# A change to a kernel

A Trainium2 kernel in Tile. Each change is traced through the code before it is run; then its result is given, and at the end why.

## The inputs

From the reference program:

~~~python
D_MODEL = 2048
BATCH = 1
SEQ = 256
DEPTH = 1
MEM_LEN = 256
MIX_W = D_MODEL
LRU_W = MIX_W // 4
LRU_BLOCKS = 4
LRU_CONV = 4
LRU_C = 8.0
ML_W = 3 * MIX_W // 8
ML_HEADS = 4
ML_DH = ML_W // ML_HEADS
ML_QKV_BLOCK = 4
ML_CONV = 4
ML_CHUNK = 128
MO_W = MIX_W - LRU_W - ML_W
MO_HEADS = 6
MO_DH = MO_W // MO_HEADS
MOBA_BLOCK = 256
MOBA_TOPK = 3
MOBA_Q_CHUNK = 16
XA_HEADS = 4
XA_DH = 128
XA_W = XA_HEADS * XA_DH
RMS_EPS = 1e-6
LN_EPS = 1e-5
NEG_INF = -1e30
SPLIT_SIZES = (LRU_W, LRU_W, ML_W, ML_W, ML_W, ML_HEADS, ML_HEADS, MO_W, MO_W, MO_W, MO_W)
IN_COLS = sum(SPLIT_SIZES)
SPLIT_POINTS = tuple(int(v) for v in np.cumsum(SPLIT_SIZES)[:-1])
kernel_name = "hybrid_lru_mlstm_moba_block"
~~~

The reference program's inputs, by name, type and shape:

~~~text
x: float32 [1, 256, 2048]
mem: float32 [1, 256, 2048]
mix_norm_g: float32 [1, 2048]
w_in: float32 [1, 2048, 6408]
lru_conv_w: float32 [1, 4, 512]
lru_conv_b: float32 [1, 512]
lru_wa: float32 [1, 4, 128, 128]
lru_ba: float32 [1, 512]
lru_wx: float32 [1, 4, 128, 128]
lru_bx: float32 [1, 512]
lru_lambda: float32 [1, 512]
ml_conv_w: float32 [1, 4, 768]
ml_conv_b: float32 [1, 768]
ml_wq: float32 [1, 192, 4, 4]
ml_wk: float32 [1, 192, 4, 4]
ml_wv: float32 [1, 192, 4, 4]
ml_bi: float32 [1, 4]
ml_bf: float32 [1, 4]
ml_norm_g: float32 [1, 768]
w_out: float32 [1, 2048, 2048]
xa_norm_g: float32 [1, 2048]
mem_norm_g: float32 [1, 2048]
xa_wq: float32 [1, 2048, 512]
xa_wkv: float32 [1, 2048, 1024]
xa_wo: float32 [1, 512, 2048]
final_norm_g: float32 [2048]
~~~

## The kernel

This version passes the check below. Parts that the changes do not touch are left out, as marked.

~~~python
from collections import deque
from contextlib import ExitStack
import concourse.bass as bass
import concourse.tile as tile
from concourse import mybir
from concourse._compat import with_exitstack
from concourse.masks import make_identity
F32 = mybir.dt.float32
F32R = mybir.dt.float32r
AF = mybir.ActivationFunctionType
OP = mybir.AluOpType
AX = mybir.AxisListType
PSUM = bass.MemoryType.PSUM
T = 256
D = 2048
NK = D // 128
ML_DH = 192
RMS_EPS = 1e-6
LN_EPS = 1e-5
SLOPES = [0.25, 0.0625, 0.015625, 0.00390625, 0.5, 0.125]
DH_SCALE = 128 ** -0.5
ML_SCALE = ML_DH ** -0.5
O_LX, O_LZ, O_U, O_O, O_Z, O_IF, O_Q, O_K, O_V, O_MZ = (
    0, 512, 1024, 1792, 2560, 3328, 3336, 4104, 4872, 5640)
def _cols(*starts):
    return [(s, 128) for s in starts]
def _t(off, *tiles):
    return [off + 128 * i for i in tiles]
GROUPS = [
# ... lines 30 to 61 left out
VEC = [("mix_g", 16), ("xa_g", 16), ("mem_g", 16), ("cw", 16), ("cb", 4), ("ba", 4), ("bx", 4),
       ("lam", 4), ("mcw", 24), ("mcb", 6), ("ng", 6), ("wq", 24), ("wk", 96), ("wv", 24), ("bif", 8)]
VO = {}
# ... lines 65 to 68 left out
NV = _n
def _chunks():
    out, off = [], 0
    for g, (name, mat, kind, act, cols) in enumerate(GROUPS):
        n = sum(c for _, c in cols)
        nk = 4 if mat == "xa_wo" else NK
        kc = 4 if n <= 256 else 2
        for j in range(nk // kc):
            out.append((g, j, kc, n, off))
            off += kc * 128 * n
    return out, off
CHUNKS, WS_SIZE = _chunks()
@with_exitstack
def kernel_body(ctx: ExitStack, tc: tile.TileContext, xT, memT, x, mem, ws, vec_d, lw_d, fg_d, out):
    nc = tc.nc
    V, S, P, G = nc.vector, nc.scalar, nc.tensor, nc.gpsimd
    cst = ctx.enter_context(tc.tile_pool(name="cst", bufs=1))
    acts = ctx.enter_context(tc.tile_pool(name="acts", bufs=8))
    wraw = ctx.enter_context(tc.tile_pool(name="wraw", bufs=4))
    whl = ctx.enter_context(tc.tile_pool(name="whl", bufs=6))
    wk = ctx.enter_context(tc.tile_pool(name="wk", bufs=1))
    bdp = ctx.enter_context(tc.tile_pool(name="bdp", bufs=2))
    sm = ctx.enter_context(tc.tile_pool(name="sm", bufs=1))
    selp = ctx.enter_context(tc.tile_pool(name="selp", bufs=1))
    accp = ctx.enter_context(tc.tile_pool(name="accp", bufs=4, space=PSUM))
    psp = ctx.enter_context(tc.tile_pool(name="psp", bufs=4, space=PSUM))
    ctx.enter_context(tc.manual_schedule())
    RAW_BUFS, SPLIT_AHEAD, WARM = 4, 4, 4
    nps = [0]
    def ps():
        nps[0] += 1
        return psp.tile([128, 512], F32, tag="ps", name=f"ps{nps[0]}")
    def big(tag, *shape):
        n = 1
        for s in shape:
            n *= s
        t = wk.tile([128, 1556], F32, tag=f"w{tag}", name=f"w{tag}")
        v = t[:, :n]
        if len(shape) == 2:
            v = v.rearrange("p (a b) -> p a b", a=shape[0])
        elif len(shape) == 3:
            v = v.rearrange("p (a b c) -> p a b c", a=shape[0], b=shape[1])
        return v
    def small(name, *shape):
        t = sm.tile([128, *shape], F32, name=name, tag=name)
        return t
    def tt(out, a, b, op):
        V.tensor_tensor(out, a, b, op)
    def stt(out, a, s, b, op0, op1):
        V.scalar_tensor_tensor(out, a, s, b, op0=op0, op1=op1)
    raw, hi_w, lo_w = {}, {}, {}
    vec = cst.tile([128, NV], F32, name="vec")
    def vc(name, i, n=1):
        return vec[:, VO[name] + i:VO[name] + i + n]
    def load(i, part=(0, 1)):
# ... lines 124 to 126 left out
        if i not in raw:
            raw[i] = wraw.tile([128, 1024], F32, tag="raw", name=f"raw{i}")
# ... lines 129 to 136 left out
    def split(i, part=(0, 1)):
# ... lines 138 to 143 left out
        else:
            h = whl.tile([128, 1024], F32R, tag="wh", name=f"wh{i}")
            l = whl.tile([128, 1024], F32R, tag="wl", name=f"wl{i}")
# ... lines 147 to 164 left out
    def act_pair(which, j):
        a = acts.tile([128, 2, 2, 256], F32R, tag="y" if which in "ym" else "x", name=f"a_{which}{j}")
        act_all[which][j] = a
        act_hi[which][j], act_lo[which][j] = a[:, :, 0, :], a[:, :, 1, :]
        return act_hi[which][j], act_lo[which][j]
    staged = {}
    def stage_load(which, src, j, part=(0, 2)):
        k0, k1 = part
        if j % 3 == 0 and k0 == 0:
            staged["big"] = big({"x": (5, 6, 7), "m": (5, 6, 9)}[which][j // 3], 3, 2, 256)
        t = staged["big"][:, j % 3]
        staged[which, j] = t
        nc.sync.dma_start(t[:, k0:k1], src[:, 2 * j + k0:2 * j + k1, :])
    def stage_split(which, gname, j, part=(0, 2)):
        t = staged[which, j]
        h, l = act_pair(which, j) if part[0] == 0 else (act_hi[which][j], act_lo[which][j])
        for kk in range(*part):
            gk = vc(gname, 2 * j + kk)
            if which == "x" and j < 1:
                V.tensor_scalar(h[:, kk, :], t[:, kk, :], gk, None, op0=OP.mult)
            else:
                S.activation(h[:, kk, :], t[:, kk, :], AF.Copy, scale=gk)
            stt(l[:, kk, :], t[:, kk, :], gk, h[:, kk, :].bitcast(F32), OP.mult, OP.subtract)
    def split_pair(which, j, src):
        h, l = act_pair(which, j)
        src = src.rearrange("p (a b) -> p a b", a=2)
        S.activation(h, src, AF.Copy)
        tt(l, src, h.bitcast(F32), OP.subtract)
    acc = {}
    def mm(i):
# ... lines 195 to 197 left out
        if j == 0:
            acc[g] = [accp.tile([128, 512], F32, tag="acc", name=f"acc_{name}{b}") for b in range(2)]
        a = acc[g]
        for kk in range(kc):
# ... lines 202 to 204 left out
            if kind == "C":
                both = act_all[act][k // 2][:, k % 2, :, :].rearrange("p a b -> p (a b)")
                for m in range(2):
                    sl = slice(kk * n + m * 128, kk * n + m * 128 + 128)
                    P.matmul(a[m], h[:, sl], both, start=first, stop=False, skip_group_check=True)
                    P.matmul(a[m][:, :256], l[:, sl], xh, start=False, stop=last, skip_group_check=True)
            elif kind == "W":
                mv_h, mv_l = xh, xl
                for m in range(n // 128):
                    o = a[m // 2][:, (m % 2) * 256:(m % 2) * 256 + 256]
                    sl = slice(kk * n + m * 128, kk * n + m * 128 + 128)
                    P.matmul(o, h[:, sl], mv_h, start=first and m % 2 == 0, stop=False, skip_group_check=True)
                    P.matmul(o, h[:, sl], mv_l, start=False, stop=False, skip_group_check=True)
                    if i:
                        P.matmul(o, l[:, sl], mv_h, start=False, stop=last, skip_group_check=True)
                for m in range(n // 128 if i == 0 else 0):
                    o = a[m // 2][:, (m % 2) * 256:(m % 2) * 256 + 256]
                    sl = slice(kk * n + m * 128, kk * n + m * 128 + 128)
                    P.matmul(o, l[:, sl], mv_h, start=False, stop=False, skip_group_check=True)
            else:
                mh, ml = h[:, kk * n:kk * n + n], l[:, kk * n:kk * n + n]
                for t in range(2):
                    if name == "cv" and j == 7:
                        continue
                    o = a[t][:, :n]
                    sl = slice(t * 128, t * 128 + 128)
                    P.matmul(o, xh[:, sl], mh, start=first, stop=False)
                    P.matmul(o, xh[:, sl], ml, start=False, stop=False)
                    P.matmul(o, xl[:, sl], mh, start=False, stop=last)
        if name == "cv" and j == 7:
            for t in range(2):
                for kk in range(2):
                    sl = slice(t * 128, t * 128 + 128)
                    xh, xl = act_hi[act][7][:, kk, sl], act_lo[act][7][:, kk, sl]
                    P.matmul(a[t], xh, h[:, kk * n:kk * n + n], start=False, stop=False)
                    P.matmul(a[t], xh, l[:, kk * n:kk * n + n], start=False, stop=False)
                    P.matmul(a[t], xl, h[:, kk * n:kk * n + n], start=False, stop=kk == 1)
    warm = small("warm", 2)
    V.memset(warm, 0.0)
    S.activation(warm, warm, AF.Copy)
    stage_load("x", xT, 0, (0, 1))
    nc.scalar.dma_start(vec[:, :16], vec_d[:, :16])
# ... lines 247 to 253 left out
    ones = cst.tile([128, 256], F32, name="ones")
    V.memset(ones, 1.0)
    p = ps()
    for _ in range(WARM):
        P.matmul(p[:, :256], ones[:, :128], ones, start=True, stop=True)
    ident = cst.tile([128, 128], F32, name="ident")
    make_identity(nc, ident)
    lw = big(9, 8, 128)
    def iota_dist(tile_ap, base):
        n = tile_ap.shape[-1]
        G.iota(tile_ap, pattern=[[-1, n]], base=base, channel_multiplier=1, allow_small_or_imprecise_dtypes=True)
        G.affine_select(tile_ap, tile_ap, pattern=[[-1, n]], compare_op=OP.is_ge, fill=1e32, base=base,
                        channel_multiplier=1)
    dmask = cst.tile([128, 32, 4], F32, name="dmask")
    bd = {}
    def expand(name, blk):
        t = bdp.tile([128, 6, 128], F32, name=f"bd_{name}", tag="bd")
        bd[name] = t
        for c in range(6):
            G.tensor_tensor(t[:, c, :].rearrange("p (b o) -> p b o", o=4), dmask,
                            blk(c)[:, None, :].to_broadcast([128, 32, 4]), OP.mult)
    def late_consts():
        G.memset(dmask, 1.0)
        G.affine_select(dmask, dmask, pattern=[[-4, 32], [0, 4]], compare_op=OP.is_ge, fill=0.0, base=0,
                        channel_multiplier=1)
        G.affine_select(dmask, dmask, pattern=[[4, 32], [0, 4]], compare_op=OP.is_ge, fill=0.0, base=3,
                        channel_multiplier=-1)
        qk, tmp = small("wqk", 6, 4), small("wqk_t", 6, 4)
        wq = vc("wq", 0, 24).rearrange("p (c o) -> p c o", o=4)
        wk_ = vc("wk", 0, 96).rearrange("p (c d o) -> p c d o", d=4, o=4)
        for o in range(4):
            dst = tmp if o else qk
            G.tensor_tensor(dst, wk_[:, :, :, o], wq[:, :, o:o + 1].to_broadcast([128, 6, 4]), OP.mult)
            if o:
                G.tensor_tensor(qk, qk, tmp, OP.add)
        expand("qk", lambda c: qk[:, c, :])
        expand("v", lambda c: vc("wv", 4 * c, 4))
    half = small("half", 8)
    V.memset(half, -0.5)
    def rstd_of(out_t, ssq, n, eps):
        V.tensor_scalar(out_t, ssq, 1.0 / n, eps, op0=OP.mult, op1=OP.add)
        w = out_t.shape[-1]
        G.tensor_tensor(out_t, out_t, half[:, :w], OP.pow)
    def log1p(out_t, e, name):
        n = e.shape[-1]
        s, q, s2 = small(name + "_s", n), small(name + "_q", n), small(name + "_s2", n)
        V.tensor_scalar(q, e, 2.0, None, op0=OP.add)
        V.reciprocal(q, q)
        tt(s, e, q, OP.mult)
        tt(s2, s, s, OP.mult)
        V.tensor_scalar(q, s2, 1.0 / 15.0, None, op0=OP.mult)
        for c in (13, 11, 9, 7, 5, 3):
            stt(q, q, 1.0 / c, s2, OP.add, OP.mult)
        stt(q, q, 1.0, s, OP.add, OP.mult)
        V.tensor_scalar(out_t, q, 2.0, None, op0=OP.mult)
    sp8, nsp8 = small("sp8", 4), small("nsp8", 4)
    def softplus_lam():
        lam = vc("lam", 0, 4)
        e, m = small("sp_e", 4), small("sp_m", 4)
        stt(e, lam, -1.0, lam, OP.mult, OP.max)
        S.activation(e, e, AF.Exp, scale=-1.0)
        log1p(sp8, e, "sp")
        V.tensor_scalar(m, lam, -1.0, 0.0, op0=OP.mult, op1=OP.max)
        tt(sp8, sp8, m, OP.add)
        V.tensor_scalar(sp8, sp8, 8.0, None, op0=OP.mult)
        V.tensor_scalar(nsp8, sp8, -1.0, None, op0=OP.mult)
    rstd = {}
    rrow = {}
    sq = {}
    def square(which, j):
        t = staged[which, j]
        if j == 0:
            sq[which] = small("mask", 512)
            S.activation(sq[which], t.rearrange("p a b -> p (a b)"), AF.Square)
        else:
            q = small("yt", 512)
            S.activation(q, t.rearrange("p a b -> p (a b)"), AF.Square)
            G.tensor_tensor(sq[which], sq[which], q, OP.add)
        if j == 7:
            G.tensor_tensor(sq[which][:, :256], sq[which][:, :256], sq[which][:, 256:], OP.add)
    ssqx = small("ssqx", 2, 2)
    xrow = {}
    def xrow_load(i):
        xrow[i] = big(i + 1, 1024)
        t, c = i // 2, i % 2 * 1024
        nc.sync.dma_start(xrow[i], x[t * 128:t * 128 + 128, c:c + 1024])
    def xrow_square(i):
        S.activation(xrow[i], xrow[i], AF.Square, accum_out=ssqx[:, i // 2, i % 2:i % 2 + 1])
    def stats(which):
        r = small(f"rstd_{which}", 2)
        rstd[which] = r
        if which == "x":
            V.reduce_sum(r, ssqx, axis=AX.X)
            rstd_of(r, r, D, RMS_EPS)
        else:
            p = ps()
            for t in range(2):
                P.matmul(p[:, t:t + 1], sq[which][:, t * 128:t * 128 + 128], ones[:, 0:1], start=True, stop=True)
            rstd_of(r, p[:, 0:2], D, RMS_EPS)
        d = small("yt", 512)[:, :256].rearrange("p (a b) -> p a b", a=2)
        for t in range(2):
            V.tensor_scalar(d[:, t, :], ident, r[:, t:t + 1], None, op0=OP.mult)
        yield
        p = ps()
        P.matmul(p[:, :256], ones[:, :128], d.rearrange("p a b -> p (a b)"), start=True, stop=True)
        rr = small("rrow", 256)
        rrow[which] = rr
        S.activation(rr, p[:, :256], AF.Copy)
    def rb(which):
        return rrow[which][:, None, :].to_broadcast([128, 2, 256])
    def bank(a, b):
        return a[b].rearrange("p (a b) -> p a b", a=2)
    def fold(dst, a, which=None):
        e = small("ev", 2, 256)
        for m in range(2):
            S.activation(e[:, m, :], a[m][:, 256:], AF.Copy)
            tt(e[:, m, :] if which else dst[:, m, :], a[m][:, :256], e[:, m, :], OP.add)
        if which:
            G.tensor_tensor(dst, e, rb(which), OP.mult)
    L = {}
    def lru_evac(a):
        xp = big(1, 4, 259)
        L["xp"] = xp
        V.memset(xp[:, :, 0:3], 0.0)
        for b in range(2):
            tt(xp[:, 2 * b:2 * b + 2, 3:259], bank(a, b), rb("x"), OP.mult)
        yield
    def lru_core():
        xp = L["xp"]
        xc = big(2, 4, 256)
        for c in range(4):
            S.activation(xc[:, c, :], xp[:, c, 0:256], AF.Identity, scale=vc("cw", 4 * c), bias=vc("cb", c))
            for j in range(1, 4):
                stt(xc[:, c, :], xp[:, c, j:j + 256], vc("cw", 4 * c + j), xc[:, c, :], OP.mult, OP.add)
            yield
        r, ig = big(3, 4, 256), big(4, 4, 256)
        for c in range(4):
            p = ps()
            P.matmul(p[:, :256], lw[:, c, :], xc[:, c, :], start=True, stop=True)
            P.matmul(p[:, 256:], lw[:, 4 + c, :], xc[:, c, :], start=True, stop=True)
            S.activation(r[:, c, :], p[:, :256], AF.Sigmoid, bias=vc("ba", c))
            S.activation(ig[:, c, :], p[:, 256:], AF.Sigmoid, bias=vc("bx", c))
            if c % 2:
                yield
        aa, th = big(5, 4, 256), big(6, 4, 256)
        for c in range(4):
            S.activation(aa[:, c, :], r[:, c, :], AF.Exp, scale=nsp8[:, c:c + 1])
            S.activation(th[:, c, :], r[:, c, :], AF.Tanh, scale=sp8[:, c:c + 1])
            if c % 2:
                yield
        tt(r, aa, aa, OP.mult)
        yield
        stt(th, r, 1.0, th, OP.add, OP.mult)
        yield
        S.activation(th, th, AF.Sqrt)
        tt(ig, ig, xc, OP.mult)
        yield
        tt(ig, th, ig, OP.mult)
        yield
        for c in range(4):
            V.tensor_tensor_scan(r[:, c, :], aa[:, c, :], ig[:, c, :], 0.0, op0=OP.mult, op1=OP.add)
        L["h"] = r
        yield
    def lru_z(a, c):
        if c == 0:
            L["sz"] = big(1, 4, 256)
        dst = L["sz"][:, c:c + 2, :]
        fold(dst, a, "x")
        yield HARD
        S.activation(dst, dst, AF.Silu)
        yield
    def lru_y():
        for j in range(2):
            yt = small("yt", 512)
            tt(yt, L["h"][:, 2 * j:2 * j + 2, :].rearrange("p a b -> p (a b)"),
               L["sz"][:, 2 * j:2 * j + 2, :].rearrange("p a b -> p (a b)"), OP.mult)
            split_pair("y", j, yt)
            yield
    M = {}
    def u_evac(a, c):
        if c == 0:
            M["u"] = big(7, 6, 259)
            V.memset(M["u"][:, :, 0:3], 0.0)
        if c < 4:
            tt(M["u"][:, c:c + 2, 3:259], bank(a, c // 2), rb("x"), OP.mult)
        else:
            fold(M["u"][:, c:c + 2, 3:259], a, "x")
        yield
    def ml_conv():
        u, uc = M["u"], big(8, 6, 256)
        M["uc"] = uc
        for c in range(6):
            S.activation(uc[:, c, :], u[:, c, 0:256], AF.Identity, scale=vc("mcw", 4 * c), bias=vc("mcb", c))
            for j in range(1, 4):
                stt(uc[:, c, :], u[:, c, j:j + 256], vc("mcw", 4 * c + j), uc[:, c, :], OP.mult, OP.add)
            yield
        for c in range(0, 6, 2):
            S.activation(uc[:, c:c + 2, :], uc[:, c:c + 2, :], AF.Silu)
        yield HARD
        yield HARD
    def o_evac(a, part):
        if part == 0:
            M["o"] = big(9, 2, 768)
            M["if"] = small("if", 2, 8)
            for t in range(2):
                stt(M["if"][:, t, :], a[t][:, 384:392], rstd["x"][:, t:t + 1], vc("bif", 0, 8), OP.mult, OP.add)
        for t in range(2):
            S.activation(M["o"][:, t, part * 384:part * 384 + 384], a[t][:, :384], AF.Sigmoid,
                         scale=rstd["x"][:, t:t + 1])
        yield
    def ml_gates():
# ... lines 465 to 468 left out
        lf3 = lf.rearrange("p (a b) -> p a b", a=2)
        stt(e3, f, -1.0, f, OP.mult, OP.max)
        S.activation(e, e, AF.Exp, scale=-1.0)
        log1p(lf, e, "lf")
        stt(lf3, f, 0.0, lf3, OP.min, OP.subtract)
        cmask = small("mask", 512)[:, :384]
        M["mask"] = cmask
        G.memset(cmask, 0.0)
        for sl, n in ((slice(0, 256), 256), (slice(256, 384), 128)):
            G.affine_select(cmask[:, sl], cmask[:, sl], pattern=[[1, n]], compare_op=OP.is_ge, fill=-1e30, base=0,
                            channel_multiplier=-1)
        w = big(6, 4, 256)[:4]
        sel = selp.tile([128, 4, 128], F32R, name="sel")
        ones_r = ones[:, :128]
        M["sel"] = sel
        for h in range(4):
            G.affine_select(sel[:, h, :], ones_r, pattern=[[0, 128]], compare_op=OP.is_equal, fill=0.0,
                            base=-h, channel_multiplier=1)
        nrow = [selp.tile([128, 256], F32R, name=f"nrow{i}") for i in range(2)]
        for r in nrow:
            G.memset(r.bitcast(F32), 0.0)
        M["nrow"] = nrow
        yield HARD
        yield HARD
        p = ps()
        for t in range(2):
            P.transpose(p[:4, t * 128:t * 128 + 128], lf3[:, t, :], ident)
            P.transpose(p[:4, 256 + t * 128:256 + t * 128 + 128], iff[:, t, 0:4], ident)
        cb, av, cm, ncm = (w[:, i, :] for i in range(4))
        V.tensor_tensor_scan(cb, ones[:4, :], p[:4, 0:256], 0.0, op0=OP.mult, op1=OP.add)
        tt(av, p[:4, 256:512], cb, OP.subtract)
        V.tensor_tensor_scan(cm, ones[:4, :], av, 0.0, op0=OP.mult, op1=OP.max)
        V.tensor_scalar(ncm, cm, -1.0, None, op0=OP.mult)
        tt(cb, ncm, cb, OP.subtract)
        nh, nl = (r[:4, :] for r in M["nrow"])
        V.tensor_copy(nh, ncm)
        tt(nl, ncm, nh.bitcast(F32), OP.subtract)
        yield HARD
        p = ps()
        for t in range(2):
            P.transpose(p[:, t * 8:t * 8 + 4], av[:, t * 128:t * 128 + 128], ident[:4, :4])
            P.transpose(p[:, t * 8 + 4:t * 8 + 8], cb[:, t * 128:t * 128 + 128], ident[:4, :4])
        p3 = p[:, :16].rearrange("p (a b) -> p a b", a=2)
        acol, enb = small("acol", 2, 4), small("enb", 2, 4)
        V.tensor_copy(acol, p3[:, :, 0:4])
        S.activation(enb, p3[:, :, 4:8], AF.Exp)
        M["acol"], M["enb"] = acol, enb
        yield HARD
    def ml_qkv():
        u, uc = M["u"], M["uc"]
        qT, v = big(2, 4, 256), big(4, 2, 4, 193)
        M["q"], M["v"] = qT, v
        qh = selp.tile([128, 4, 256], F32, name="qh")
        M["qh"] = qh
        for i in range(4):
            G.memset(qh[64 - 64 * (i % 2):128 - 64 * (i % 2), i, :], 0.0)
        V.memset(v[:, :, :, 192:193], 1.0)
        for c in range(0, 6, 2):
            p = ps()
            for cc in range(2):
                P.matmul(p[:, cc * 256:cc * 256 + 256], bd["qk"][:, c + cc, :], uc[:, c + cc, :], start=True, stop=True)
            for cc in range(2):
                pc = p[:, cc * 256:cc * 256 + 256]
                if c + cc in (1, 4):
                    for i in range(2):
                        r = slice(64 * i, 64 * i + 64)
                        S.activation(M["qh"][r, (c + cc) // 3 * 2 + i, :], pc[r], AF.Copy, scale=ML_SCALE)
                else:
                    S.activation(qT[:, FULL.index(c + cc), :], pc, AF.Copy, scale=ML_SCALE)
            yield
        for t in range(2):
            for hp in range(2):
                p = ps()
                for c in range(3):
                    P.matmul(p[:, c * 128:c * 128 + 128], u[:, 3 * hp + c, 3 + t * 128:3 + t * 128 + 128],
                             bd["v"][:, 3 * hp + c, :], start=True, stop=True)
                S.activation(v[:, t, 2 * hp:2 * hp + 2, 0:192], p[:, :384].rearrange("p (a b) -> p a b", a=2), AF.Copy)
            yield
    FULL = [0, 2, 3, 5]
    HALF = [1, 1, 4, 4]
    def ml_heads():
        qT, qh, kT, v = M["q"], M["qh"], M["uc"], M["v"]
        acol, cmask = M["acol"], M["mask"]
        hh = big(3, 2, 768)
        M["h"] = hh
        E, Sp, PT, ND = {}, {}, {}, {}
        def scores(h):
            pn = ps()
            for i in range(2):
                P.matmul(pn[:, :256], M["sel"][:, h, :], M["nrow"][i], start=i == 0, stop=i == 1)
            e = small(f"mo_l{h % 3}", 384)
            E[h] = e
            stt(e[:, :256], pn[:, :256], acol[:, 0, h:h + 1], cmask[:, :256], OP.add, OP.add)
            stt(e[:, 256:], pn[:, 128:256], acol[:, 1, h:h + 1], cmask[:, 256:], OP.add, OP.add)
            S.activation(e, e, AF.Exp)
            p = ps()
            f, hf = FULL[h], HALF[h]
            for sl, s0, j0 in ((slice(0, 256), 0, 0), (slice(256, 384), 128, 128)):
                P.matmul(p[:, sl], kT[:, f, s0:s0 + 128], qT[:, h, j0:256], start=True, stop=False)
                P.matmul(p[:, sl], kT[:, hf, s0:s0 + 128], qh[:, h, j0:256], start=False, stop=True)
            tt(e, p[:, :384], e, OP.mult)
        def values(h):
            e = E[h]
            for t in range(2):
                if h % 2 == 0:
                    ND[t] = ps()
                o = ND[t][:, (h % 2) * 193:(h % 2) * 193 + 193]
                P.matmul(o, e[:, t * 128:t * 128 + 128], v[:, 0, h, :], start=True, stop=t == 0)
                if t:
                    P.matmul(o, e[:, 256:384], v[:, 1, h, :], start=False, stop=True)
        def outputs(hp):
            for t in range(2):
                nd = ND[t][:, :386].rearrange("p (a b) -> p a b", a=2)
                rd = small("ml_rd", 2)
                tt(rd, nd[:, :, 192], M["enb"][:, t, 2 * hp:2 * hp + 2], OP.max)
                stt(rd, nd[:, :, 192], -1.0, rd, OP.mult, OP.max)
                V.reciprocal(rd, rd)
                for hh_ in range(2):
                    h = 2 * hp + hh_
                    sl = slice(h * 192, h * 192 + 192)
                    stt(hh[:, t, sl], nd[:, hh_, 0:192], rd[:, hh_:hh_ + 1], M["o"][:, t, sl], OP.mult, OP.mult)
        for n in range(6):
            if n < 4:
# ... lines 592 to 599 left out
    def ml_norm():
        hh = M["h"]
        mv, rs = small("ml_mv", 8, 2), small("ml_rs", 8)
        for t in range(2):
# ... lines 604 to 607 left out
            yield
        V.tensor_scalar(rs, mv[:, :, 1], LN_EPS, None, op0=OP.add)
        G.tensor_tensor(rs, rs, half[:, :8], OP.pow)
        yield
        for t in range(2):
            for h in range(4):
                sl = slice(h * 192, h * 192 + 192)
                i = 4 * t + h
                V.tensor_scalar(hh[:, t, sl], hh[:, t, sl], mv[:, i, 0:1], rs[:, i:i + 1], op0=OP.subtract, op1=OP.mult)
            yield
    def gate_z(group, a):
        if group == "z0":
            M["sz"] = big(6, 2, 768)
            parts = [(0, 512, M["sz"], 0)]
        elif group == "z1":
            B["sz"] = big(2, 2, 768)
            parts = [(0, 256, M["sz"], 512), (256, 512, B["sz"], 0)]
        else:
            parts = [(0, 512, B["sz"], 256)]
        for t in range(2):
            for c0, c1, dst, d0 in parts:
                S.activation(dst[:, t, d0:d0 + c1 - c0], a[t][:, c0:c1], AF.Silu, scale=rstd["x"][:, t:t + 1])
        yield
    def to_channels(src, c):
        p = ps()
        for cc in range(2):
            for t in range(2):
                P.transpose(p[:, cc * 256 + t * 128:cc * 256 + t * 128 + 128],
                            src[:, t, (c + cc) * 128:(c + cc) * 128 + 128], ident)
        return p
    def ml_y():
        hh, sz = M["h"], M["sz"]
        for t in range(2):
            tt(hh[:, t, :], hh[:, t, :], sz[:, t, :], OP.mult)
        yield
        for j in range(3):
            p = to_channels(hh, 2 * j)
            h, l = act_pair("y", 2 + j)
            for cc in range(2):
                sl = slice(cc * 256, cc * 256 + 256)
                ng = vc("ng", 2 * j + cc)
                S.activation(h[:, cc, :], p[:, sl], AF.Copy, scale=ng)
                stt(l[:, cc, :], p[:, sl], ng, h[:, cc, :].bitcast(F32), OP.mult, OP.subtract)
            yield
    B = {}
    def qk_evac(which, tag, a, c):
        if c == 0:
            B[which] = big(tag, 6, 256)
        fold(B[which][:, c:c + 2, :], a, "x")
        yield
    def v_evac(a, part):
        if part == 0:
            B["v"] = big(9, 2, 768)
        for t in range(2):
            S.activation(B["v"][:, t, part * 384:part * 384 + 384], a[t][:, :384], AF.Copy, scale=rstd["x"][:, t:t + 1])
        yield
    def mo_heads():
# ... lines 665 to 667 left out
        iota_dist(dist[:, 128:], 128)
        o = big(1, 2, 768)
        B["o"] = o
        Lg, PT, RS = {}, {}, {}
        def scores(h):
            p = ps()
            P.matmul(p[:, 0:128], q[:, h, 0:128], k[:, h, 0:128], start=True, stop=True)
            P.matmul(p[:, 128:384], q[:, h, 128:256], k[:, h, :], start=True, stop=True)
            l = small(f"mo_l{h % 3}", 384)
            Lg[h] = l
            stt(l, dist, -SLOPES[h] / DH_SCALE, p[:, :384], OP.mult, OP.add)
            mx, sm_ = small(f"mo_mx{h % 3}", 2), small(f"mo_sm{h}", 2)
            V.reduce_max(mx[:, 0:1], l[:, 0:128], axis=AX.X)
            V.reduce_max(mx[:, 1:2], l[:, 128:384], axis=AX.X)
            V.tensor_scalar(mx, mx, -DH_SCALE, None, op0=OP.mult)
            for t, sl in ((0, slice(0, 128)), (1, slice(128, 384))):
                S.activation(l[:, sl], l[:, sl], AF.Exp, scale=DH_SCALE, bias=mx[:, t:t + 1], accum_out=sm_[:, t:t + 1])
            V.reciprocal(sm_, sm_)
            RS[h] = sm_
        def transposes(h):
            l = Lg[h]
            p = ps()
            for i in range(3):
                P.transpose(p[:, i * 128:i * 128 + 128], l[:, i * 128:i * 128 + 128], ident)
            pt = small(f"mo_p{h % 3}", 384)
            PT[h] = pt
            S.activation(pt, p[:, :384], AF.Copy)
        def values(h):
            pt = PT[h]
            p = ps()
            vs = slice(h * 128, h * 128 + 128)
            P.matmul(p[:, 0:128], pt[:, 0:128], v[:, 0, vs], start=True, stop=True)
            P.matmul(p[:, 128:256], pt[:, 128:256], v[:, 0, vs], start=True, stop=False)
            P.matmul(p[:, 128:256], pt[:, 256:384], v[:, 1, vs], start=False, stop=True)
            for t in range(2):
                S.activation(o[:, t, vs], p[:, t * 128:t * 128 + 128], AF.Copy, scale=RS[h][:, t:t + 1])
        for n in range(10):
            if n >= 4:
# ... lines 706 to 711 left out
    def mo_y(j0, j1):
        o, sl = B["o"], slice(256 * j0, 256 * j1)
        for t in range(2):
            tt(o[:, t, sl], o[:, t, sl], B["sz"][:, t, sl], OP.mult)
        yield
        for j in range(j0, j1):
            split_pair("y", 5 + j, to_channels(o, 2 * j))
            yield
    X1 = {}
    XT_TAGS = (3, 4, 7, 8)
    ssq1 = small("ssq1", 2, 4)
    def x1_load(g):
        X1[g] = big(XT_TAGS[g], 2, 512)
        nc.sync.dma_start(X1[g], bass.AP(tensor=x.tensor, offset=x.offset + g * 512,
                                         ap=[[D, 128], [128 * D, 2], [1, 512]]))
        yield
    def x1_evac(a, g):
        t1 = X1[g]
        for t in range(2):
            tt(t1[:, t, :], a[t], t1[:, t, :], OP.add)
            junk = small("yt", 512)
            S.activation(junk, t1[:, t, :], AF.Square, accum_out=ssq1[:, t, g:g + 1])
        yield
        for j in range(2):
            p = ps()
            for kk in range(2):
                for t in range(2):
                    P.transpose(p[:, kk * 256 + t * 128:kk * 256 + t * 128 + 128],
                                t1[:, t, (2 * j + kk) * 128:(2 * j + kk) * 128 + 128], ident)
            split_pair("h", 2 * g + j, p)
            yield
    def x1_rstd():
        r = small("rstd_1", 2)
        rstd["1"] = r
        V.reduce_sum(r, ssq1, axis=AX.X)
        rstd_of(r, r, D, RMS_EPS)
        yield
    C = {}
    def ck_evac(a, c):
        if c == 0:
            C["k"] = big(1, 4, 256)
        fold(C["k"][:, c:c + 2, :], a, "m")
        yield
    def cq_evac(a, c):
        if c == 0:
            C["q"] = big(2, 4, 256)
        qT = C["q"]
        fold(qT[:, c:c + 2, :], a)
        if c == 0:
            yield
            return
        sc, nsc = small("ca_sc", 2), small("ca_nsc", 2)
        V.tensor_scalar(sc, rstd["1"], DH_SCALE, None, op0=OP.mult)
        V.tensor_scalar(nsc, rstd["1"], -DH_SCALE, None, op0=OP.mult)
        yield
        pr = [big(6, 4, 256), big(9, 4, 256)]
        for t in range(2):
            mx, sm_ = small(f"ca_mx{t}", 4), small(f"ca_sm{t}", 4)
            for hp in range(2):
                p = ps()
                for hh_ in range(2):
                    h = 2 * hp + hh_
                    P.matmul(p[:, hh_ * 256:hh_ * 256 + 256], qT[:, h, t * 128:t * 128 + 128], C["k"][:, h, :],
                             start=True, stop=True)
                V.reduce_max(mx[:, 2 * hp:2 * hp + 2], p.rearrange("p (a b) -> p a b", a=2), axis=AX.X)
                V.tensor_scalar(mx[:, 2 * hp:2 * hp + 2], mx[:, 2 * hp:2 * hp + 2], nsc[:, t:t + 1], None, op0=OP.mult)
                for hh_ in range(2):
                    h = 2 * hp + hh_
                    S.activation(pr[t][:, h, :], p[:, hh_ * 256:hh_ * 256 + 256], AF.Exp, scale=sc[:, t:t + 1],
                                 bias=mx[:, h:h + 1], accum_out=sm_[:, h:h + 1])
            V.reciprocal(sm_, sm_)
            for h in range(4):
                V.tensor_scalar(pr[t][:, h, :], pr[t][:, h, :], sm_[:, h:h + 1], None, op0=OP.mult)
            yield
        C["pT"] = [big(2, 4, 2, 128), big(5, 4, 2, 128)]
        for t in range(2):
            for hp in range(2):
                p = ps()
                for i in range(4):
                    h, m = 2 * hp + i // 2, i % 2
                    P.transpose(p[:, i * 128:i * 128 + 128], pr[t][:, h, m * 128:m * 128 + 128], ident)
                S.activation(C["pT"][t][:, 2 * hp:2 * hp + 2, :, :].rearrange("p a b c -> p (a b c)"), p, AF.Copy)
            yield
    def c_pair(t):
        a = acts.tile([128, 2, 2, 256], F32R, tag="x", name=f"a_c{t}")
        return a[:, 0, :, :], a[:, 1, :, :]
    def cv_out(a):
        v = [wk.tile([128, 512], F32, tag=f"w{i}", name=f"cv{i}") for i in (6, 1)]
        S.activation(v[0], a[0], AF.Copy, scale=rstd["m"][:, 0:1])
        V.tensor_scalar(v[1], a[1], rstd["m"][:, 1:2], None, op0=OP.mult)
        C["oh"], C["ol"] = [], []
        pv = [ps(), ps()]
        for t in range(2):
            for h in range(4):
                P.matmul(pv[t][:, h * 128:h * 128 + 128], v[0][:, h * 128:h * 128 + 128], C["pT"][t][:, h, 0, :],
                         start=h == 0, stop=False, skip_group_check=True)
        for t in range(2):
            p = pv[t]
            for h in range(4):
                P.matmul(p[:, h * 128:h * 128 + 128], v[1][:, h * 128:h * 128 + 128], C["pT"][t][:, h, 1, :],
                         start=False, stop=True, skip_group_check=True)
            oh, ol = (v.rearrange("p a b -> p (a b)") for v in c_pair(t))
            S.activation(oh, p, AF.Copy)
            tt(ol, p, oh.bitcast(F32), OP.subtract)
            C["oh"].append(oh)
            C["ol"].append(ol)
    ssq2 = small("ssq2", 2, 5)
    fgt = []
    XG = {}
    def fg_load(tags):
        for i, tag in enumerate(tags):
            t = big(tag, 1024)
            fgt.append(t)
            nc.sync.dma_start(t, bass.AP(tensor=fg_d.tensor, offset=fg_d.offset + i * 1024, ap=[[0, 128], [1, 1024]]))
    def wo_unit(first, g, t, parts=1):
        w = 512 // parts
        xg = acts.tile([128, 2, 2, 256], F32, tag="y", name=f"xg{g}{t}")
        xg = xg.rearrange("p a b c -> p (a b c)")[:, :512]
        XG[g, t] = xg
        for c in range(parts):
            p = ps()[:, :w]
            for h in range(4):
                i = first + 2 * g + h // 2
                hw, lw_ = hi_w[i], lo_w[i]
                sl, n = slice(h * 128, h * 128 + 128), (h % 2) * 512 + c * w
                P.matmul(p, C["oh"][t][:, sl], hw[:, n:n + w], start=h == 0, stop=False)
                P.matmul(p, C["oh"][t][:, sl], lw_[:, n:n + w], start=False, stop=False)
                P.matmul(p, C["ol"][t][:, sl], hw[:, n:n + w], start=False, stop=h == 3)
            cs = slice(c * w, c * w + w)
            x1 = X1[g][:, t, cs]
            tt(x1, p, x1, OP.add)
            S.activation(p, x1, AF.Square, accum_out=ssq2[:, t, g + c:g + c + 1])
            if g == 3 and c == parts - 1:
                part = small(f"rstd_2{t}", 1)
                V.reduce_sum(part, ssq2[:, t, 0:g + c], axis=AX.X)
                V.tensor_scalar(part, part, 1.0 / D, RMS_EPS, op0=OP.mult, op1=OP.add)
                rstd[f"2{t}"] = part
            gc = (g % 2) * 512 + c * w
            tt(xg[:, cs], x1, fgt[g // 2][:, gc:gc + w], OP.mult)
    def final(t):
        r = rstd[f"2{t}"]
        stt(r, ssq2[:, t, 3 + t:4 + t], 1.0 / D, r, OP.mult, OP.add)
        G.tensor_tensor(r, r, half[:, :1], OP.pow)
        for g in range(4):
            x1 = XG[g, t]
            if g % 2:
                S.activation(x1, x1, AF.Copy, scale=r)
                nc.sync.dma_start(out[t * 128:t * 128 + 128, g * 512:g * 512 + 512], x1)
            else:
                V.tensor_scalar(x1, x1, r, None, op0=OP.mult)
                nc.sync.dma_start(out[t * 128:t * 128 + 128, g * 512:g * 512 + 512], x1)
    queue = deque()
    def bg(*gens):
        queue.extend(gens)
    def urgent(*gens):
        for g in reversed(gens):
            queue.appendleft(g)
    HARD = True
    def step(n=1):
        while queue and n > 0:
            try:
                if next(queue[0]):
                    return
                n -= 1
            except StopIteration:
                queue.popleft()
    def drain():
        while queue:
            step()
    def idle(n):
        for _ in range(n):
            yield
    def mem_stats():
        for j in range(10):
            if j < 8:
                stage_load("m", memT, j)
            if j >= 2:
                square("m", j - 2)
            yield
        yield from idle(2)
        yield from stats("m")
    def call(f, *args):
        f(*args)
        return
        yield
    def done(name, a):
# ... lines 898 to 940 left out
        elif name.startswith("cq"):
            urgent(cq_evac(a, int(name[2])))
        elif name == "cv":
            C["acc"] = a
    first_wo = next(i for i, c in enumerate(CHUNKS) if GROUPS[c[0]][0] == "wo0")
    NS = first_wo
# ... lines 947 to 955 left out
    for i in range(NS):
        while nsx < 8 and nsx <= i + 2:
            stage_split("x", "mix_g", nsx)
            nsx += 1
# ... lines 960 to 999 left out
def kernel(**inputs):
# ... lines 1001 to 1005 left out
    def tok_t(m):
        return np.ascontiguousarray(m.T.reshape(NK, 128, T).transpose(1, 0, 2))
# ... lines 1008 to 1015 left out
    def col(v):
        return v.reshape(-1, 128).T
    def taps(w):
        return w.T.reshape(-1, 128, 4).transpose(1, 0, 2).reshape(128, -1)
    def blocks(w):
        return w.reshape(6, 128, 4).transpose(1, 0, 2).reshape(128, 24)
    vec = np.concatenate([
# ... lines 1023 to 1028 left out
        np.tile(np.concatenate([a["ml_bi"][0], a["ml_bf"][0]])[None, :], (128, 1))], axis=1)
# ... lines 1030 to 1034 left out
    aps = [nc.dram_tensor(k, v.shape, F32, kind="ExternalInput").ap() for k, v in arrays.items()]
    out = nc.dram_tensor("out", (T, D), F32, kind="ExternalOutput").ap()
# ... lines 1037 to 1041 left out
~~~

## The check

Each version is built for the chip and then run in the instruction-level simulator with its race detector on. The run must end, and the outputs must be finite and agree with the reference within bounds. A version can fail by a data race, a semaphore race, a deadlock, NaN or inf, wrong values, a read of memory that it has not written, or a refusal by the build. The simulator fills memory that was never written with NaN and refuses most reads of bytes that still belong to an earlier tile. Tile gives a tile its slot at its first write; tiles of one tag take their slots in the order in which the code first writes them, while other ready work may be reordered; a deadlock over slots is found when the kernel is built. The race detector takes semaphore waits and drains, with what follows from them, as order. Queue order serves between TensorE's matmuls and transposes, except in the row-tile case below; on another engine it does not order a compute instruction's write after an earlier compute instruction's read, whatever the distance. It also counts as data races, when nothing orders them, two engines on one PSUM bank and 32-partition quadrant, reads included; two matmuls from different row tiles of one tiling mode into one bank and quadrant; and two Pool instructions in which different Q7 cores both read or both write the same 16 partitions, the cores being counted from each operand's start partition. A wait on an engine's compute instruction covers its earlier compute instructions. Most reads of SBUF or PSUM bytes last written under another tensor's name are refused, padding included.

## Change 1, to the kernel above

~~~diff
--- before.py
+++ after.py
@@ -370,6 +370,15 @@
             tt(e[:, m, :] if which else dst[:, m, :], a[m][:, :256], e[:, m, :], OP.add)
         if which:
             G.tensor_tensor(dst, e, rb(which), OP.mult)
+    def halves(h, l, a, which=None):
+        e = small("ev", 2, 256)
+        for m in range(2):
+            S.activation(e[:, m, :], a[m][:, 256:], AF.Copy)
+            tt(e[:, m, :], a[m][:, :256], e[:, m, :], OP.add)
+        if which:
+            G.tensor_tensor(e, e, rb(which), OP.mult)
+        S.activation(h, e, AF.Copy)
+        tt(l, e, h.bitcast(F32), OP.subtract)
     L = {}
     def lru_evac(a):
         xp = big(1, 4, 259)
@@ -518,7 +527,7 @@
         u, uc = M["u"], M["uc"]
         qT, v = big(2, 4, 256), big(4, 2, 4, 193)
         M["q"], M["v"] = qT, v
-        qh = selp.tile([128, 4, 256], F32, name="qh")
+        qh = selp.tile([128, 4, 256], F32, tag="qh", name="qh")
         M["qh"] = qh
         for i in range(4):
             G.memset(qh[64 - 64 * (i % 2):128 - 64 * (i % 2), i, :], 0.0)
@@ -749,14 +758,15 @@
     C = {}
     def ck_evac(a, c):
         if c == 0:
-            C["k"] = big(1, 4, 256)
-        fold(C["k"][:, c:c + 2, :], a, "m")
+            C["kl"], C["kh"] = big(1, 4, 256).bitcast(F32R), big(5, 4, 256).bitcast(F32R)
+        halves(C["kh"][:, c:c + 2, :], C["kl"][:, c:c + 2, :], a, "m")
         yield
     def cq_evac(a, c):
         if c == 0:
-            C["q"] = big(2, 4, 256)
-        qT = C["q"]
-        fold(qT[:, c:c + 2, :], a)
+            C["ql"] = big(2, 4, 256).bitcast(F32R)
+            C["qh"] = selp.tile([128, 4, 256], F32R, tag="qh", name="cqh")
+        qh, ql, kh, kl = C["qh"], C["ql"], C["kh"], C["kl"]
+        halves(qh[:, c:c + 2, :], ql[:, c:c + 2, :], a)
         if c == 0:
             yield
             return
@@ -771,8 +781,10 @@
                 p = ps()
                 for hh_ in range(2):
                     h = 2 * hp + hh_
-                    P.matmul(p[:, hh_ * 256:hh_ * 256 + 256], qT[:, h, t * 128:t * 128 + 128], C["k"][:, h, :],
-                             start=True, stop=True)
+                    o, sl = p[:, hh_ * 256:hh_ * 256 + 256], slice(t * 128, t * 128 + 128)
+                    P.matmul(o, qh[:, h, sl], kh[:, h, :], start=hh_ == 0, stop=False, skip_group_check=True)
+                    P.matmul(o, qh[:, h, sl], kl[:, h, :], start=False, stop=False, skip_group_check=True)
+                    P.matmul(o, ql[:, h, sl], kh[:, h, :], start=False, stop=True, skip_group_check=True)
                 V.reduce_max(mx[:, 2 * hp:2 * hp + 2], p.rearrange("p (a b) -> p a b", a=2), axis=AX.X)
                 V.tensor_scalar(mx[:, 2 * hp:2 * hp + 2], mx[:, 2 * hp:2 * hp + 2], nsc[:, t:t + 1], None, op0=OP.mult)
                 for hh_ in range(2):
@@ -783,38 +795,52 @@
             for h in range(4):
                 V.tensor_scalar(pr[t][:, h, :], pr[t][:, h, :], sm_[:, h:h + 1], None, op0=OP.mult)
             yield
-        C["pT"] = [big(2, 4, 2, 128), big(5, 4, 2, 128)]
+        ph = C["ph"] = [big(2, 4, 256).bitcast(F32R), big(5, 4, 256).bitcast(F32R)]
+        pl = C["pl"] = [big(1, 4, 256).bitcast(F32R), selp.tile([128, 4, 256], F32R, tag="qh", name="pl1")]
         for t in range(2):
             for hp in range(2):
                 p = ps()
                 for i in range(4):
                     h, m = 2 * hp + i // 2, i % 2
                     P.transpose(p[:, i * 128:i * 128 + 128], pr[t][:, h, m * 128:m * 128 + 128], ident)
-                S.activation(C["pT"][t][:, 2 * hp:2 * hp + 2, :, :].rearrange("p a b c -> p (a b c)"), p, AF.Copy)
+                p = p.rearrange("p (a b c) -> p a b c", a=2, b=2)
+                for m in range(2):
+                    h = ph[m][:, 2 * hp:2 * hp + 2, t * 128:t * 128 + 128]
+                    S.activation(h, p[:, :, m, :], AF.Copy)
+                    tt(pl[m][:, 2 * hp:2 * hp + 2, t * 128:t * 128 + 128], p[:, :, m, :], h.bitcast(F32), OP.subtract)
             yield
     def c_pair(t):
         a = acts.tile([128, 2, 2, 256], F32R, tag="x", name=f"a_c{t}")
         return a[:, 0, :, :], a[:, 1, :, :]
     def cv_out(a):
-        v = [wk.tile([128, 512], F32, tag=f"w{i}", name=f"cv{i}") for i in (6, 1)]
-        S.activation(v[0], a[0], AF.Copy, scale=rstd["m"][:, 0:1])
-        V.tensor_scalar(v[1], a[1], rstd["m"][:, 1:2], None, op0=OP.mult)
+        vh, vl = [], []
+        for m in range(2):
+            v = big((6, 9)[m], 2, 512).bitcast(F32R)
+            r = rstd["m"][:, m:m + 1]
+            S.activation(v[:, 0, :], a[m], AF.Copy, scale=r)
+            stt(v[:, 1, :], a[m], r, v[:, 0, :].bitcast(F32), OP.mult, OP.subtract)
+            vh.append(v[:, 0, :])
+            vl.append(v[:, 1, :])
         C["oh"], C["ol"] = [], []
         pv = [ps(), ps()]
-        for t in range(2):
-            for h in range(4):
-                P.matmul(pv[t][:, h * 128:h * 128 + 128], v[0][:, h * 128:h * 128 + 128], C["pT"][t][:, h, 0, :],
-                         start=h == 0, stop=False, skip_group_check=True)
-        for t in range(2):
-            p = pv[t]
-            for h in range(4):
-                P.matmul(p[:, h * 128:h * 128 + 128], v[1][:, h * 128:h * 128 + 128], C["pT"][t][:, h, 1, :],
-                         start=False, stop=True, skip_group_check=True)
-            oh, ol = (v.rearrange("p a b -> p (a b)") for v in c_pair(t))
-            S.activation(oh, p, AF.Copy)
-            tt(ol, p, oh.bitcast(F32), OP.subtract)
+        def part(h, m):
+            o, vs = pv[h // 2][:, h % 2 * 256:h % 2 * 256 + 256], slice(h * 128, h * 128 + 128)
+            P.matmul(o, vh[m][:, vs], C["ph"][m][:, h, :], start=m == 0 and h % 2 == 0, stop=False, skip_group_check=True)
+            P.matmul(o, vh[m][:, vs], C["pl"][m][:, h, :], start=False, stop=False, skip_group_check=True)
+            P.matmul(o, vl[m][:, vs], C["ph"][m][:, h, :], start=False, stop=m == 1, skip_group_check=True)
+        def outs(hp):
+            oh, ol = c_pair(hp)
+            src = pv[hp].rearrange("p (a b) -> p a b", a=2)
+            S.activation(oh, src, AF.Copy)
+            tt(ol, src, oh.bitcast(F32), OP.subtract)
             C["oh"].append(oh)
             C["ol"].append(ol)
+        for h, m in ((0, 0), (1, 0), (2, 0), (0, 1), (1, 1)):
+            part(h, m)
+        outs(0)
+        for h, m in ((3, 0), (2, 1), (3, 1)):
+            part(h, m)
+        outs(1)
     ssq2 = small("ssq2", 2, 5)
     fgt = []
     XG = {}
@@ -833,10 +859,11 @@
             for h in range(4):
                 i = first + 2 * g + h // 2
                 hw, lw_ = hi_w[i], lo_w[i]
-                sl, n = slice(h * 128, h * 128 + 128), (h % 2) * 512 + c * w
-                P.matmul(p, C["oh"][t][:, sl], hw[:, n:n + w], start=h == 0, stop=False)
-                P.matmul(p, C["oh"][t][:, sl], lw_[:, n:n + w], start=False, stop=False)
-                P.matmul(p, C["ol"][t][:, sl], hw[:, n:n + w], start=False, stop=h == 3)
+                n, sl = (h % 2) * 512 + c * w, slice(t * 128, t * 128 + 128)
+                oh, ol = C["oh"][h // 2][:, h % 2, sl], C["ol"][h // 2][:, h % 2, sl]
+                P.matmul(p, oh, hw[:, n:n + w], start=h == 0, stop=False)
+                P.matmul(p, oh, lw_[:, n:n + w], start=False, stop=False)
+                P.matmul(p, ol, hw[:, n:n + w], start=False, stop=h == 3)
             cs = slice(c * w, c * w + w)
             x1 = X1[g][:, t, cs]
             tt(x1, p, x1, OP.add)
~~~

### Trace

1. The hunks, in order.
- `halves` is new: it uses the `ev` small tile, two accumulator banks and two F32R destinations.
- The `qh` tile in `selp` gets an explicit tag `qh`.
- `ck_evac`: `C["k"]` in w1 becomes `kl` in w1 and `kh` in w5.
- `cq_evac`: `C["q"]` in w2 becomes `ql` in w2 plus `cqh` under tag `qh`. The scores take three F32R matmuls per head.
- The probabilities become `ph` in w2 and w5, and `pl` in w1 and tag `qh`. They are indexed by key half m, with tokens in the columns.
- `cv_out`: `v` is split into high and low in w6 and w9, the output groups go by head pair, and `part` and `outs` are added.
- `wo_unit`: `oh` and `ol` are indexed by head pair, head and token half.

2. `halves`. For m=0 and 1, `S.activation(e[:, m, :], a[m][:, 256:], AF.Copy)` and then `tt(e[:, m, :], a[m][:, :256], e[:, m, :], OP.add)` fill all 512 elements of `e`. The vector instruction has one PSUM input and one SBUF input, which is legal. `G.tensor_tensor(e, e, rb(which), OP.mult)` touches SBUF only, in place and at equal partitions, so each core reads and writes its own 16 partitions. `S.activation(h, e, AF.Copy)` and `tt(l, e, h.bitcast(F32), OP.subtract)` follow, both ordered by Tile's tracking. For ck the row factor is the memory rstd, as in `fold`; cq has none. The values are those of `fold`, split in two.

3. Does w5 still hold something when `kh` is first written? Printed users of w5 are the x and m staging, `aa` in `lru_core`, and later the old `pT`. The tags of `qk_evac` are in unprinted parts. The old `C["k"]` already took w1, where `B["o"]` lives, and `C["k"]` is read as late as cq. `o = big(1, 2, 768)` and all its readers in `mo_y` must come before `ck_evac` in code order, since the matmuls of `out0` to `out3`, which precede `ck0`, need the `y` pairs that `mo_y` makes. `mo_y` needs what `mo_heads` wrote, so reads of q and k in the heads are earlier too, whichever tag they have. The memory staging ends before, because the `m` pairs that the ck matmuls read come from it. `x1_load` takes only 3, 4, 7 and 8. w5 is free by release.

4. Tag `qh`, one slot, 4096 bytes per partition for each of its three tiles. `M["qh"]` is last read by `scores` in `ml_heads`; cq needs the residual stream, hence the mLSTM output, so `cqh` follows. `cqh` is read in the score loop for t=0 and t=1, and `pl1` is first written after that loop. The three follow one another with no overlap. No slot growth results, unless the earlier default tag was something else, in which case only a name changes.

5. Tags around the probabilities. `ql` (w2), `kh` (w5) and `kl` (w1) are read only by the score matmuls, all issued before `ph = C["ph"] = ...` is written. The new first writes wait for those matmuls; the matmuls wait for nothing of the new tiles. No cycle.

6. Scores by bank. t=0, hp=0: `start=hh_ == 0` on h=0 clears the whole bank's bits and writes columns 0 to 255; the next two matmuls add. h=1 begins with `start=False` on columns 256 to 511, whose bits are clear, so it overwrites and the next two add. But does only the first matmul of h=0 carry start? The expression holds only on the `qh`/`kh` line; the other two have False. The Trainium skill's PSUM page gives exactly this idiom: first flag once per bank and disjoint columns. The last trip, t=1 and hp=1, has the same pattern in a fresh `ps()`. The reader `V.reduce_max` comes after all six.

7. Shapes: `qh[:, h, sl]` is 128 x 128, `kh[:, h, :]` 128 x 256, both F32R. The dropped low-by-low product is of the order of the squared rounding, as in `mm`.

8. Transposed probabilities. `i` runs over (head, m): column block 0 is head 2hp m=0, 1 is m=1, 2 is head 2hp+1 m=0. After `p.rearrange("p (a b c) -> p a b c", a=2, b=2)`, `p[:, :, m, :]` is [128, 2, 128], heads by tokens, with keys of half m on the partitions. The destination `ph[m][:, 2 * hp:2 * hp + 2, t * 128:t * 128 + 128]` matches. Over t and hp the four writes fill all 4 x 256 columns of each of `ph[0]`, `ph[1]`, `pl[0]`, `pl[1]`. The name `h` is rebound, but the `i` loop sets it anew before use.

9. `cv_out` tags. `big((6, 9)[m], 2, 512)` needs 1024 of 1556 columns. w6 and w9 held `pr[0]` and `pr[1]`, whose last readers are the transposes, before `cv_out` since it reads `C["ph"]`. Could `fg_load` already have put a gain tile in w9? Its call is not printed. It takes two tags at once. Before `cv_out`, the old version held 3, 4, 7, 8 for x1 and 2, 5 for pT, and would still claim 6 and 1. Only w9 among the printed tags was spare then, so two tags suggest a call after `cv_out`; a tag outside 1 to 9 cannot be excluded. This stays open and is not counted as a fault.

10. `v` halves: `S.activation(v[:, 0, :], a[m], AF.Copy, scale=r)` writes before the `stt` reads `v[:, 0, :].bitcast(F32)` in the same tile. `stt` has one PSUM tensor, one SBUF tensor and a pointer scalar, which is legal.

11. Output groups. The order is (0,0) start in bank 0; (1,0) no start, clear columns 256 up; (2,0) start in bank 1; (0,1), (1,1) add. All twelve matmuls of bank 0 are issued before `outs(0)`. Then (3,0) overwrites clear columns in bank 1, and (2,1), (3,1) add. No second clear hits an open group. The later matmuls go to the other bank, so they do not meet the reads of bank 0.

12. Output indexing. `part` gives dims on partitions and 256 tokens per head. `c_pair(hp)` yields [128, 2, 256], heads by tokens, equal to `src`. `wo_unit` takes `C["oh"][h // 2][:, h % 2, sl]` with `sl` the token half t: 128 dims by 128 tokens of head h, paired with the same weight rows as before. For h=3, t=1: pair 1, head 1, tokens 128 to 255. Correct. Two `acts` tiles of tag x are taken, as before.

13. F32R views of an F32 tile: `big(...).bitcast(F32R)` is written through the F32R view by ScalarE and VectorE, and read through it by the matmuls. The producers therefore round. Does the builder want a tile declared F32R? The earlier tiles fed to F32R matmuls were so declared, and the Trainium skill does not say. Nothing printed shows a refusal, so this remains a residual risk. All names match, since views share one tile.

14. Weighing: no certain fault is found. The riskiest new access is the write of `kh` into w5 at ck; it closes by `o = big(1, 2, 768)`, which had to be finished before the old w1 key tile. Next are w9 against the unprinted gain load, and the bitcast operands. The forecast is that the version passes.

Verdict before the run: it passes the check (chance of passing: 79 in 100).

### Result

The version passed the check.

## Why change 1 passed

A near version deadlocked:

~~~text
DeadlockException: Deadlock detected!
Tile ev_4098 (needed by I-4104, InstTensorTensor from kernel.py::372) is waiting for a slot of tag 'ev' (without tag= or offset=, a tile's tag is its name) of pool 'sm' (bufs=1); all of that tag's slots are held by ev_4099.
Tile raw152_4117 (needed by I-4118, InstDMACopy from kernel.py::135) is waiting for a slot of tag 'raw' of pool 'wraw' (bufs=4); all of that tag's slots are held by raw148_3986, raw149_4018, raw150_4048, raw151_4078.
If the tiles on a line above must be live at the same time, raise bufs= for their tag or give some of them another tag.
  line 1060, in kernel: with tile.TileContext(nc) as tc:
~~~

From that version to this one:

~~~diff
--- before.py
+++ after.py
@@ -373,5 +373,9 @@
     def halves(h, l, a, which=None):
         e = small("ev", 2, 256)
-        fold(e, a, which)
+        for m in range(2):
+            S.activation(e[:, m, :], a[m][:, 256:], AF.Copy)
+            tt(e[:, m, :], a[m][:, :256], e[:, m, :], OP.add)
+        if which:
+            G.tensor_tensor(e, e, rb(which), OP.mult)
         S.activation(h, e, AF.Copy)
         tt(l, e, h.bitcast(F32), OP.subtract)
~~~

The place where it could most easily have broken is the scratch tile in `halves`. Pool `sm` has `bufs=1`, so tag `ev` has one slot. `e = small("ev", 2, 256)` is the only `ev` tile in the call, and `G.tensor_tensor(e, e, rb(which), OP.mult)` scales it in place; `h` and `l` are then made from it.

The near version called `fold(e, a, which)` there. `fold` makes its own `ev` tile, so two were live. In the `which` branch the inner one (`ev_4099`) was written first, by the activation, and took the slot. `G.tensor_tensor(dst, e, rb(which), OP.mult)` must then write the outer one (`ev_4098`) while reading the inner one. The inner tile cannot be released before that instruction, and the instruction cannot start without the slot. The message says so: `ev_4098` waits, `ev_4099` holds. The `raw152_4117` wait is likely a consequence of the same stall.

In the kernel before the change, `fold` was safe because every printed `dst` is a `big` tile with another tag. The deciding rule, a slot taken at first write, comes from the section on the check; the slot count comes from the code and the message. The near version was stopped in the build, so nothing reached a chip.

The trace in hindsight. No step decided the slot of tag `ev`: step 2 followed the values in `halves` and named `fold`, but never counted the live `ev` tiles, which is the real risk here.

Step 5 is false in "are read only by the score matmuls": `tt(l, e, h.bitcast(F32), OP.subtract)` also reads `kh`. That read comes earlier, so no cycle follows.

Steps 3 and 9 rest on tags and calls that are left out. The pass settles for the check the open doubt of step 9 about `w9` and that of step 13 about the F32R views. The message settles step 4: without `tag=` or `offset=` a tile's tag is its name, so `qh` already had that tag.

To carry over. When a helper that allocates a scratch tile in a `bufs=1` pool calls another that allocates the same tag, count the tiles live in the one instruction that reads one and first-writes the other.
